# A change to a kernel

A Trainium2 kernel in Tile for eight cores. Each change is traced through the code before it is run; then its result is given, and at the end why.

## The inputs

From the reference program:

~~~python
D_MODEL = 1024
BATCH = 1
SEQ = 1024
DEPTH = 1
CHUNK = 64
Q_BLOCK = 128
EPS = 1e-6
D_MIX = D_MODEL
CONV_W = D_MIX // 4
CONV_K = 3
DIFF_HEADS = 4
DIFF_DH = D_MIX // 16
DIFF_DV = 2 * DIFF_DH
DIFF_W = DIFF_HEADS * DIFF_DV
GLA_HEADS = 4
GLA_DK = D_MIX // 16
GLA_DV = D_MIX // 16
GLA_W = GLA_HEADS * GLA_DV
GLA_RANK = 16
GLA_TAU = 16.0
D_FF = 4 * D_MODEL
SIZES = (CONV_W, CONV_W, CONV_W,
         DIFF_HEADS * 2 * DIFF_DH, DIFF_HEADS * 2 * DIFF_DH, DIFF_W,
         GLA_HEADS * GLA_DK, GLA_HEADS * GLA_DK, GLA_W, GLA_W, GLA_RANK)
D_IN = sum(SIZES)
SPLITS = tuple(int(s) for s in np.cumsum(SIZES)[:-1])
kernel_name = 'hybrid_conv_diffattn_gla_block'
_drawn_inputs = setup_float32
def setup_float32(seed: int = 0) -> dict:
    key = jax.random.key(0)
    ks = jax.random.split(key, 15)
    def nrm(k, shape, scale):
        return jax.random.normal(k, shape, jnp.float32) * scale
    return {
        'x': nrm(ks[0], (BATCH, SEQ, D_MODEL), 1.0),
        'ln1_g': 1.0 + nrm(ks[1], (DEPTH, D_MODEL), 0.02),
        'w_in': nrm(ks[2], (DEPTH, D_MODEL, D_IN), D_MODEL ** -0.5),
        'conv_w': nrm(ks[3], (DEPTH, CONV_K, CONV_W), CONV_K ** -0.5),
        'q_norm_g': 1.0 + nrm(ks[4], (DEPTH, DIFF_DH), 0.02),
        'k_norm_g': 1.0 + nrm(ks[5], (DEPTH, DIFF_DH), 0.02),
        'diff_lambda': nrm(ks[6], (DEPTH, 4, DIFF_DH), 0.1),
        'diff_subln_g': 1.0 + nrm(ks[7], (DEPTH, DIFF_DV), 0.02),
        'gla_alpha_w': nrm(ks[8], (DEPTH, GLA_RANK, GLA_HEADS * GLA_DK), GLA_RANK ** -0.5),
        'gla_alpha_b': nrm(ks[9], (DEPTH, GLA_HEADS * GLA_DK), 0.01),
        'gla_norm_g': 1.0 + nrm(ks[10], (DEPTH, GLA_DV), 0.02),
        'w_out': nrm(ks[11], (DEPTH, D_MIX, D_MODEL), D_MIX ** -0.5),
        'ln2_g': 1.0 + nrm(ks[12], (DEPTH, D_MODEL), 0.02),
        'w_mlp1': nrm(ks[13], (DEPTH, D_MODEL, D_FF), D_MODEL ** -0.5),
        'w_mlp2': nrm(ks[14], (DEPTH, D_FF, D_MODEL), D_FF ** -0.5),
    }
def setup_float32(seed=0):
    import zlib
    import numpy as np
    out = dict(_drawn_inputs(seed))
    spreads = {}
    factors = {'q_norm_g': 7.083,
     'k_norm_g': 6.072,
     'diff_subln_g': 5.63,
     'gla_alpha_b': 8.0,
     'gla_norm_g': 8.0,
     'ln2_g': 3.605}
    for name, (base, spread) in spreads.items():
        noise = np.random.default_rng([zlib.crc32(name.encode()), seed]).standard_normal(out[name].shape)
        drawn = base * np.exp(spread * noise) if base else spread * noise
        out[name] = __import__('jax').numpy.asarray(drawn.astype(out[name].dtype))
    for name, factor in factors.items():
        out[name] = (out[name] * factor).astype(out[name].dtype)
    return out
def setup_inputs():
    return {k: jnp.asarray(v).astype(jnp.bfloat16) for k, v in setup_float32(0).items()}
~~~

## The kernel

This version passes the check below. Parts that the changes do not touch are left out, as marked.

~~~python
import ml_dtypes
import numpy as np
import concourse.bass as bass
from concourse import mybir
BF = mybir.dt.bfloat16
F32 = mybir.dt.float32
F32R = mybir.dt.float32r
ACTF = mybir.ActivationFunctionType
ALU = mybir.AluOpType
AX = mybir.AxisListType
GROUP = [list(range(8))]
EPS = 1e-6
# ... lines 13 to 18 left out
def _tables():
    p = np.arange(128)
    same = (p[:, None] // 64) == (p[None, :] // 64)
    ident = np.eye(128)
    tri = (same & (p[:, None] <= p[None, :])).astype(np.float64)
    blk = same.astype(np.float64) / 64.0
    common = np.concatenate([ident, tri, blk], axis=1).astype(np.float32)
    dmat = np.zeros((8, 128, 256), np.float32)
    krow = np.zeros((8, 1024), np.float32)
    for c in range(8):
# ... lines 29 to 33 left out
        dmat[c, :, 128:256] = d.T
        krow[c] = slope * np.arange(1024)
    return common.astype(ml_dtypes.bfloat16), dmat.astype(ml_dtypes.bfloat16), krow
def kernel(tc, ins, outs):
# ... lines 38 to 42 left out
    x = ins["x"][0]
    w_in = ins["w_in"][0].rearrange("(k p) f -> p k f", p=128)
    w_out = ins["w_out"][0].rearrange("(k p) f -> p k f", p=128)
    w1d = ins["w_mlp1"][0].rearrange("(k p) f -> p k f", p=128)
    w2d = ins["w_mlp2"][0].rearrange("(k p) f -> p k f", p=128)
    xr = x.rearrange("(t p) d -> p t d", p=128)
    sb_cm = tc.sbuf_pool(name="sb", bufs=1)
    psa_cm = tc.psum_pool(name="psa", bufs=4)
    pss_cm = tc.psum_pool(name="pss", bufs=2)
    ov_cm = tc.sbuf_pool(name="ov", bufs=1)
    with sb_cm as sb, ov_cm as ov, psa_cm as psa, pss_cm as pss:
        def bank(shape, dt=F32):
            return psa.tile(shape, dt, tag="a", name="pa")
        def bank2(shape=(128, 1024), dt=F32):
            return pss.tile(list(shape), dt, tag="s", name="ps")
        wo = sb.tile([128, 8, 1024], BF, name="wo")
        w1 = sb.tile([128, 8, 4096], BF, name="w1")
        pa_cm = tc.sbuf_pool(name="pa", bufs=1)
        wk_cm = tc.sbuf_pool(name="wk", bufs=1)
        with pa_cm as pa, wk_cm as wk:
            nc.scalar.add_instruction(mybir.InstLoadActFuncSet(name=nc.get_next_instruction_name(), ins=[], outs=[], act_func_set_id=6))
            common = sb.tile([128, 384], BF, name="common")
            nc.scalar.dma_start(out=common[:], in_=common_d[:, :])
# ... lines 66 to 80 stand in the diff
            nc.sync.dma_start(out=wuc[:, :, 64:80], in_=w_in[:, :, 3328:3344])
            nc.sync.dma_start(out=wuc[:, :, 0:32], in_=w_in[:, :, bass.ds(pid_sp * 32, 32)])
# ... lines 83 to 92 stand in the diff
            nc.sync.dma_start(out=wg[:, :, 64:128], in_=w_in[:, :, bass.ds(2560 + hoff * 64, 64)])
            nc.sync.dma_start(out=wn[:, :, 0:128], in_=w_in[:, :, bass.ds(1792 + hoff * 128, 128)])
            nc.sync.dma_start(out=wn[:, :, 128:160], in_=w_in[:, :, bass.ds(2816 + pid_sp * 32, 32)])
            nc.sync.dma_start(out=wn[:, :, 160:192], in_=w_in[:, :, bass.ds(3072 + pid_sp * 32, 32)])
            nc.sync.dma_start(out=wn[:, :, 192:224], in_=w_in[:, :, bass.ds(256 + pid_sp * 32, 32)])
            qg = pa.tile([128, 2], BF, name="qg")
            nc.gpsimd.dma_start(out=qg[64:128, 0:1], in_=ins["q_norm_g"][0].rearrange("(p o) -> p o", o=1))
            nc.gpsimd.dma_start(out=qg[64:128, 1:2], in_=ins["k_norm_g"][0].rearrange("(p o) -> p o", o=1))
            aw = pa.tile([128, 64], BF, name="aw")
            nc.gpsimd.memset(aw[64:96, :], 0.0)
            nc.gpsimd.dma_start(out=aw[64:80, :], in_=ins["gla_alpha_w"][0])
            nc.gpsimd.dma_start(out=aw[80:81, :], in_=ins["gla_alpha_b"][0:1, :])
            cw = pa.tile([32, 3], BF, name="cw")
            nc.gpsimd.dma_start(out=cw[:], in_=ins["conv_w"][0].rearrange("k c -> c k"))
            lamb = sb.tile([128, 4, 64], BF, name="lamb")
            gd = sb.tile([128, 3], BF, name="gd")
            g2 = sb.tile([128, 8], BF, name="g2")
            xown = sb.tile([128, 1024], BF, name="xown")
            nc.sync.dma_start(out=lamb[:], in_=ins["diff_lambda"][0].rearrange("(o a) b -> o a b", o=1).to_broadcast([128, 4, 64]))
            nc.sync.dma_start(out=gd[:, 0:1], in_=ins["diff_subln_g"][0].rearrange("(p o) -> p o", o=1))
            nc.sync.dma_start(out=gd[0:64, 1:2], in_=ins["gla_norm_g"][0].rearrange("(p o) -> p o", o=1))
            nc.sync.dma_start(out=gd[64:128, 1:2], in_=ins["gla_norm_g"][0].rearrange("(p o) -> p o", o=1))
            nc.sync.dma_start(out=g2[:], in_=ins["ln2_g"][0].rearrange("(k p) -> p k", p=128))
            nc.sync.dma_start(out=xown[:], in_=x[bass.ds(pid_sp * 128, 128), :])
            for k in range(2):
                nc.sync.dma_start(out=wo[:, 4 * k:4 * k + 4, :], in_=w_out[:, 4 * k:4 * k + 4, :])
            for f in range(4):
# ... lines 120 to 400 stand in the diff
        pb_cm = tc.sbuf_pool(name="pb", bufs=1, reuse_waits="tile")
        wb_cm = tc.sbuf_pool(name="wb", bufs=1, reuse_waits="tile")
        with pb_cm as pb, wb_cm as wk:
            w2.append(pb.tile([128, 32, 384], BF, name="w22"))
            w2.append(pb.tile([128, 32, 128], BF, name="w23"))
            for q, (c0, cw_) in ((2, (512, 384)), (3, (896, 128))):
                nc.vector.tensor_copy(out=w2[q][0:1, 0, 0:1], in_=RD[0:1, 0, 0:1])
                nc.sync.dma_start(out=w2[q][:], in_=w2d[:, :, c0:c0 + cw_])
            lpr = pb.tile([128, 2, 64], F32, name="lpr")
            nc.gpsimd.tensor_tensor(out=lpr[:], in0=lamb[:, 0:4:2, :], in1=lamb[:, 1:4:2, :], op=ALU.mult)
            lsum = pb.tile([128, 2], F32, name="lsum")
            nc.vector.tensor_reduce(out=lsum[:], in_=lpr[:], axis=AX.X, op=ALU.add)
            lex = pb.tile([128, 2], F32, name="lex")
            nc.scalar.activation(out=lex[:], in_=lsum[:], func=ACTF.Exp)
            nlam = pb.tile([128, 1], F32, name="nlam")
            nc.vector.scalar_tensor_tensor(out=nlam[:], in0=lex[:, 1:2], scalar=-0.2, in1=lex[:, 0:1], op0=ALU.add, op1=ALU.subtract)
            gdf = pb.tile([128, 2], F32, name="gdf")
            nc.vector.tensor_scalar(out=gdf[:, 0:1], in0=gd[:, 0:1], scalar1=0.8, scalar2=None, op0=ALU.mult)
# ... lines 419 to 423 left out
            nc.gpsimd.tensor_copy(out=Y[:, 0:256].rearrange("p (s c) -> p s c", s=8), in_=RA[:, :, 64:96])
            sqg = wk.tile([128, 8, 32], F32, tag="sqg", name="sqg")
            nc.gpsimd.tensor_tensor(out=sqg[:], in0=RA[:, :, 0:32], in1=RA[:, :, 0:32], op=ALU.mult)
            nc.vector.tensor_reduce(out=ms12[:, 4:8], in_=sqg[:].rearrange("p (h c) e -> p h (c e)", c=2), axis=AX.X, op=ALU.add)
            nc.scalar.activation(out=rst[:, 4:8], in_=ms12[:, 4:8], func=ACTF.Ln, scale=1.0 / 64, bias=epst[:, 0:1])
            nc.scalar.activation(out=rst[:, 4:8], in_=rst[:, 4:8], func=ACTF.Exp, scale=-0.5)
            yg = wk.tile([128, 8, 32], F32, tag="yg", name="yg")
            nc.gpsimd.tensor_tensor(out=yg[:], in0=RA[:, :, 0:32], in1=RA[:, :, 32:64], op=ALU.mult)
            nc.gpsimd.tensor_tensor(out=Y[:, 768:1024].rearrange("p (h e) -> p h e", h=4),
                                    in0=yg[:].rearrange("p (h c) e -> p h (c e)", c=2),
                                    in1=rst[:, 4:8].unsqueeze(2).to_broadcast([128, 4, 64]), op=ALU.mult)
# ... lines 435 to 475 left out
            junk2 = wk.tile([128, 1024], BF, tag="junk", name="junk")
# ... lines 477 to 491 left out
            for q, (c0, cw_) in enumerate(((0, 256), (256, 256), (512, 384), (896, 128))):
                qs = slice(c0, c0 + cw_)
# ... lines 494 to 499 left out
                with tc.collective(replica_groups=GROUP, shared_outs=[ev[:]], sems=1) as cc:
                    (recv,) = cc.sems
                    inc = cc.remote_dma_broadcast_einops(ev[:], mine[:], remote_sem=recv, repeat="R p f -> S p R f")
                    cc.wait_inc(recv, inc, acquire=[ev[:]])
                nc.sync.dma_start(out=outs[0][0].rearrange("(s p) d -> p s d", p=128)[:, :, qs], in_=ev[:])
~~~

## The check

Each version is built for the chip and then run in the instruction-level simulator with its race detector on. The run must end, and the outputs must be finite and agree with the reference within bounds. A version can fail by a data race, a semaphore race, a deadlock, NaN or inf, wrong values, a read of memory that it has not written, or a refusal by the build. The simulator fills memory that was never written with NaN and refuses most reads of bytes that still belong to an earlier tile. Tile gives a tile its slot at its first write; tiles of one tag take their slots in the order in which the code first writes them, while other ready work may be reordered; a deadlock over slots is found when the kernel is built.

## Change 1, to the kernel above

~~~diff
--- before.py
+++ after.py
@@ -66,15 +66,15 @@
             ident, tri, blk = common[:, 0:128], common[:, 128:256], common[:, 256:384]
             X = [ov.tile([128, 2, 1024], BF, name=f"X{c}", offset=4096 * c) for c in range(4)]
             for c in range(4):
-                nc.scalar.dma_start(out=X[c][:], in_=xr[:, 2 * c:2 * c + 2, :])
+                (nc.sync if c % 2 else nc.scalar).dma_start(out=X[c][:], in_=xr[:, 2 * c:2 * c + 2, :])
             g1 = pa.tile([128, 8], BF, name="g1")
-            nc.sync.dma_start(out=g1[:], in_=ins["ln1_g"][0].rearrange("(k p) -> p k", p=128))
+            nc.scalar.dma_start(out=g1[:], in_=ins["ln1_g"][0].rearrange("(k p) -> p k", p=128))
             pid_sp = nc.sync.partition_id()
             hoff = (pid_sp // 2)
-            wqk = pa.tile([128, 8, 128], BF, name="wqk")
-            wg = pa.tile([128, 8, 128], BF, name="wg")
-            wuc = pa.tile([128, 8, 80], BF, name="wuc")
-            wn = pa.tile([128, 8, 224], BF, name="wn")
+            wqk = ov.tile([128, 8, 128], BF, name="wqk", offset=32768)
+            wg = ov.tile([128, 8, 128], BF, name="wg", offset=34816)
+            wuc = ov.tile([128, 8, 80], BF, name="wuc", offset=40448)
+            wn = ov.tile([128, 8, 224], BF, name="wn", offset=36864)
             dm = pa.tile([128, 256], BF, name="dm")
             nc.sync.dma_start(out=wqk[:, :, 0:64], in_=w_in[:, :, bass.ds(768 + pid_sp * 64, 64)])
             nc.sync.dma_start(out=wqk[:, :, 64:128], in_=w_in[:, :, bass.ds(1280 + pid_sp * 64, 64)])
@@ -83,10 +83,6 @@
             nc.sync.dma_start(out=wuc[:, :, 32:64], in_=w_in[:, :, bass.ds(512 + pid_sp * 32, 32)])
             qaug = pa.tile([128, 1024], F32R, name="qaug")
             kaug = pa.tile([128, 1024], F32R, name="kaug")
-            nc.vector.memset(kaug[64:128, :].bitcast(F32), 0.0)
-            nc.vector.memset(kaug[96:97, :].bitcast(F32), 1.0)
-            nc.vector.memset(qaug[64:128, :].bitcast(F32), 0.0)
-            nc.vector.memset(qaug[64:65, :].bitcast(F32), 1.0)
             nc.sync.dma_start(out=dm[:], in_=dmat_d[bass.ds(pid_sp, 1), :, :].rearrange("o p f -> (o p) f"))
             nc.sync.dma_start(out=kaug[64:65, :].bitcast(F32), in_=krow_d[bass.ds(pid_sp, 1), :])
             nc.sync.dma_start(out=wg[:, :, 0:64], in_=w_in[:, :, bass.ds(2304 + hoff * 64, 64)])
@@ -120,281 +116,362 @@
                 for kk in range(2):
                     nc.sync.dma_start(out=w1[:, 4 * kk:4 * kk + 4, f * 1024:(f + 1) * 1024],
                                       in_=w1d[:, 4 * kk:4 * kk + 4, f * 1024:(f + 1) * 1024])
+            onesb = pa.tile([128, 512], BF, name="onesb")
+            nc.vector.memset(onesb[:], 1.0)
             epst = sb.tile([128, 1], F32, name="epst")
-            nc.vector.memset(epst[:], EPS)
-            onesb = pa.tile([128, 128], BF, name="onesb")
-            nc.vector.memset(onesb[:], 1.0)
             epsb = pa.tile([128, 128], BF, name="epsb")
-            nc.vector.memset(epsb[:], EPS)
             gqk = pa.tile([128, 1], F32, name="gqk")
-            nc.vector.scalar_tensor_tensor(out=gqk[64:128, :], in0=qg[64:128, 0:1], scalar=0.125,
-                                           in1=qg[64:128, 1:2], op0=ALU.mult, op1=ALU.mult)
             sgn = pa.tile([128, 1], F32, name="sgn")
-            nc.vector.memset(sgn[0:64, :], 1.0 / 16.0)
-            nc.vector.memset(sgn[64:128, :], -1.0 / 16.0)
             wt = pa.tile([128, 8, 128], F32, tag="wt", name="wt")
             wqh = pa.tile([128, 8, 128], BF, name="wqh")
             wql = pa.tile([128, 8, 128], BF, name="wql")
             wgs = pa.tile([128, 8, 128], BF, name="wgs")
             wus = pa.tile([128, 8, 80], BF, name="wus")
             wns = pa.tile([128, 8, 224], BF, name="wns")
-            def gb(n):
-                return g1[:].unsqueeze(2).to_broadcast([128, 8, n])
-            nc.vector.tensor_tensor(out=wt[:], in0=wqk[:], in1=gb(128), op=ALU.mult)
-            nc.vector.tensor_copy(out=wqh[:], in_=wt[:])
-            nc.vector.tensor_tensor(out=wql[:], in0=wt[:], in1=wqh[:], op=ALU.subtract)
-            nc.gpsimd.tensor_tensor(out=wns[:], in0=wn[:], in1=gb(224), op=ALU.mult)
-            nc.gpsimd.tensor_tensor(out=wgs[:], in0=wg[:], in1=gb(128), op=ALU.mult)
-            nc.gpsimd.tensor_tensor(out=wus[:], in0=wuc[:], in1=gb(80), op=ALU.mult)
             xT = ov.tile([128, 8, 1024], BF, name="xT", offset=16384)
             ss = pa.tile([128, 8], F32, name="ss")
             rr = pa.tile([128, 8], F32, name="rr")
             vv = pa.tile([128, 8], F32, name="vv")
+            lnv = pa.tile([128, 8], F32, name="lnv")
             diagr = pa.tile([128, 8, 128], BF, name="diagr")
             diagv = pa.tile([128, 8, 128], BF, name="diagv")
             R = pa.tile([128, 1024], BF, name="R")
-            def xpose(hf):
-                for i in range(4 * hf, 4 * hf + 4):
-                    tp = bank([128, 8, 128], BF)
+            R2 = pa.tile([32, 1024], F32, name="R2")
+            V = pa.tile([128, 8, 226], BF, name="V")
+            negm = pa.tile([128, 8], F32, name="negm")
+            nmh = pa.tile([128, 8], BF, name="nmh")
+            nml = pa.tile([128, 8], BF, name="nml")
+            SA = sb.tile([128, 8, 96], BF, name="SA")
+            SD = sb.tile([128, 8, 128], BF, name="SD")
+            RA = sb.tile([128, 8, 96], BF, name="RA")
+            RD = sb.tile([128, 8, 128], BF, name="RD")
+            U = pa.tile([64, 512], F32, name="U")
+            Z = pa.tile([32, 1026], BF, name="Z")
+            aT = pa.tile([128, 1024], BF, name="aT")
+            wd = pa.tile([32, 3, 32], BF, name="wd")
+            cwf = pa.tile([32, 3], F32, name="cwf")
+            la = pa.tile([128, 8, 64], BF, name="la")
+            EB = pa.tile([128, 1024], F32, tag="wt", name="EB")
+            qin = pa.tile([64, 1024], BF, name="qin")
+            kin = pa.tile([64, 1024], BF, name="kin")
+            kt = pa.tile([128, 8, 64], BF, name="kt")
+            att = pa.tile([128, 8, 128], BF, name="att")
+            sc0 = pa.tile([64, 32, 16], F32, name="sc0")
+            sc1 = pa.tile([64, 32, 16], F32, name="sc1")
+            Ssb = pa.tile([64, 512], F32, name="Ssb")
+            Sb = pa.tile([64, 16, 32], BF, name="Sb")
+            def gb(n, k0=0, k1=8):
+                return g1[:, k0:k1].unsqueeze(2).to_broadcast([128, k1 - k0, n])
+            T = {}
+            def tr(i):
+                if i % 2 == 0:
+                    T["t"] = bank2((128, 2, 8, 128), BF)
+                for k in range(8):
+                    nc.tensor.transpose(T["t"][:, i % 2, k, :], X[i // 2][:, i % 2, k * 128:(k + 1) * 128], ident)
+                dst = xT[:, :, i * 128:(i + 1) * 128]
+                if i in (3, 7):
+                    nc.scalar.copy(out=dst, in_=T["t"][:, i % 2, :, :])
+                else:
+                    nc.vector.tensor_copy(out=dst, in_=T["t"][:, i % 2, :, :])
+            def stat(i):
+                junk = wk.tile([128, 1024], BF, tag="junk", name="junk")
+                nc.scalar.activation(out=junk[:], in_=X[i // 2][:, i % 2, :], func=ACTF.Square, accum_out=ss[:, i:i + 1])
+            def rstd(n):
+                s4 = slice(4 * n, 4 * n + 4)
+                nc.vector.tensor_scalar(out=vv[:, s4], in0=ss[:, s4], scalar1=1.0 / 1024, scalar2=EPS, op0=ALU.mult, op1=ALU.add)
+                nc.scalar.activation(out=lnv[:, s4], in_=vv[:, s4], func=ACTF.Ln)
+                nc.scalar.activation(out=rr[:, s4], in_=lnv[:, s4], func=ACTF.Exp, scale=-0.5)
+                nc.vector.tensor_tensor(out=diagv[:, s4, :], in0=ident.unsqueeze(1).to_broadcast([128, 4, 128]),
+                                        in1=vv[:, s4].unsqueeze(2).to_broadcast([128, 4, 128]), op=ALU.mult)
+                nc.vector.tensor_tensor(out=diagr[:, s4, :], in0=ident.unsqueeze(1).to_broadcast([128, 4, 128]),
+                                        in1=rr[:, s4].unsqueeze(2).to_broadcast([128, 4, 128]), op=ALU.mult)
+            def half(n):
+                return slice(n * 512, n * 512 + 512)
+            def qk_mm(n):
+                ps = bank([128, 512])
+                T["qk", n] = ps
+                for w in (wqh, wql):
                     for k in range(8):
-                        nc.tensor.transpose(tp[:, k, :], X[i // 2][:, i % 2, k * 128:(k + 1) * 128], ident)
-                    nc.vector.tensor_copy(out=xT[:, :, i * 128:(i + 1) * 128], in_=tp[:])
-                    junk = wk.tile([128, 1024], BF, tag="junk", name="junk")
-                    nc.scalar.activation(out=junk[:], in_=X[i // 2][:, i % 2, :], func=ACTF.Square, accum_out=ss[:, i:i + 1])
-                    if i % 4 == 3:
-                        s4 = slice(i - 3, i + 1)
-                        nc.vector.tensor_scalar(out=vv[:, s4], in0=ss[:, s4], scalar1=1.0 / 1024, scalar2=EPS,
-                                                op0=ALU.mult, op1=ALU.add)
-                        lnv = wk.tile([128, 4], F32, tag="lnv", name="lnv")
-                        nc.scalar.activation(out=lnv[:], in_=vv[:, s4], func=ACTF.Ln)
-                        nc.scalar.activation(out=rr[:, s4], in_=lnv[:], func=ACTF.Exp, scale=-0.5)
-                        for j in range(i - 3, i + 1):
-                            nc.vector.tensor_scalar(out=diagv[:, j, :], in0=ident, scalar1=vv[:, j:j + 1], scalar2=None, op0=ALU.mult)
-                            nc.vector.tensor_scalar(out=diagr[:, j, :], in0=ident, scalar1=rr[:, j:j + 1], scalar2=None, op0=ALU.mult)
-            def qkproj(n):
-                t0 = n * 512
-                ts_ = slice(t0, t0 + 512)
-                ps = bank([128, 512])
-                for k in range(8):
-                    nc.tensor.matmul(ps[:], lhsT=wqh[:, k, :], rhs=xT[:, k, ts_], start=(k == 0), stop=False)
-                    nc.tensor.matmul(ps[:], lhsT=wql[:, k, :], rhs=xT[:, k, ts_], start=False, stop=(k == 7))
+                        nc.tensor.matmul(ps[:], lhsT=w[:, k, :], rhs=xT[:, k, half(n)], start=(w is wqh and k == 0), stop=(w is wql and k == 7))
+            def qk_sq(n):
                 sq = wk.tile([128, 512], BF, tag="sq", name="sq")
-                nc.scalar.activation(out=sq[:], in_=ps[:], func=ACTF.Square)
+                nc.scalar.activation(out=sq[:], in_=T["qk", n][:], func=ACTF.Square)
+                T["sq"] = sq
+            def qk_ms(n):
                 ms = bank([128, 512])
-                nc.tensor.matmul(ms[:], lhsT=blk, rhs=sq[:], start=True, stop=False)
+                nc.tensor.matmul(ms[:], lhsT=blk, rhs=T["sq"][:], start=True, stop=False)
                 nc.tensor.matmul(ms[:], lhsT=epsb[:], rhs=diagv[:, 4 * n:4 * n + 4, :], start=False, stop=True)
                 lnm = wk.tile([128, 512], F32, tag="lnm", name="lnm")
                 nc.scalar.activation(out=lnm[:], in_=ms[:], func=ACTF.Ln)
                 rs = wk.tile([128, 512], F32, tag="rs", name="rs")
                 nc.scalar.activation(out=rs[:], in_=lnm[:], func=ACTF.Exp, scale=-0.5)
-                nc.vector.tensor_tensor(out=qaug[0:64, ts_], in0=ps[0:64, :], in1=rs[0:64, :], op=ALU.mult)
-                nc.vector.scalar_tensor_tensor(out=kaug[0:64, ts_], in0=ps[64:128, :], scalar=gqk[64:128, 0:1],
+                T["rs"] = rs
+            def qk_out(n):
+                ps, rs = T["qk", n], T["rs"]
+                nc.vector.scalar_tensor_tensor(out=kaug[0:64, half(n)], in0=ps[64:128, :], scalar=gqk[64:128, 0:1],
                                                in1=rs[64:128, :], op0=ALU.mult, op1=ALU.mult)
+                nc.vector.tensor_tensor(out=qaug[0:64, half(n)], in0=ps[0:64, :], in1=rs[0:64, :], op=ALU.mult)
+            def rbc(n):
                 rp = bank([128, 512])
-                nc.tensor.matmul(rp[:], lhsT=onesb[:], rhs=diagr[:, 4 * n:4 * n + 4, :], start=True, stop=True)
-                nc.scalar.copy(out=R[:, ts_], in_=rp[:])
-            V = pa.tile([128, 8, 224 + 2], BF, name="V")
-            nc.gpsimd.memset(V[:, :, 1:2], 1.0)
-            def vproj(hf):
-                for i in range(4 * hf, 4 * hf + 4):
-                    if i % 2 == 0:
-                        vp = bank([128, 2, 224])
-                    for k in range(8):
-                        nc.tensor.matmul(vp[:, i % 2, :], lhsT=xT[:, k, i * 128:(i + 1) * 128], rhs=wns[:, k, :],
-                                         start=(k == 0), stop=(k == 7))
-                    if i % 2 == 1:
-                        nc.vector.tensor_tensor(out=V[:, i - 1:i + 1, 2:226], in0=vp[:],
-                                                in1=rr[:, i - 1:i + 1].unsqueeze(2).to_broadcast([128, 2, 224]), op=ALU.mult)
-            SA = sb.tile([128, 8, 96], BF, name="SA")
-            SD = sb.tile([128, 8, 128], BF, name="SD")
-            RA = sb.tile([128, 8, 96], BF, name="RA")
-            RD = sb.tile([128, 8, 128], BF, name="RD")
-            negm = pa.tile([128, 8], F32, name="negm")
-            nmh = pa.tile([128, 8], BF, name="nmh")
-            nml = pa.tile([128, 8], BF, name="nml")
-            PT = {}
-            def pass1(blkq):
-                for i in range(4 * blkq, 4 * blkq + 4):
-                    S = bank2()
-                    qs = qaug[:, i * 128:(i + 1) * 128]
-                    pos = 0
-                    while pos < i * 128:
-                        w = min(512, i * 128 - pos)
-                        nc.tensor.matmul(S[:, pos:pos + w], lhsT=qs, rhs=kaug[:, pos:pos + w], start=True, stop=True)
-                        pos += w
-                    nc.tensor.matmul(S[:, pos:pos + 128], lhsT=qs, rhs=kaug[:, pos:pos + 128], start=True, stop=False)
-                    nc.tensor.matmul(S[:, pos:pos + 128], lhsT=ident, rhs=dm[:, 0:128], start=False, stop=True)
-                    nc.vector.tensor_reduce(out=negm[:, i:i + 1], in_=S[:, 0:pos + 128], axis=AX.X, op=ALU.max, negate=True)
-                s4 = slice(4 * blkq, 4 * blkq + 4)
-                nc.vector.tensor_copy(out=nmh[:, s4], in_=negm[:, s4])
-                nc.vector.tensor_tensor(out=nml[:, s4], in0=negm[:, s4], in1=nmh[:, s4], op=ALU.subtract)
+                nc.tensor.matmul(rp[:], lhsT=onesb[:, 0:128], rhs=diagr[:, 4 * n:4 * n + 4, :], start=True, stop=True)
+                nc.scalar.copy(out=R[:, half(n)], in_=rp[:])
+                nc.scalar.activation(out=R2[:, half(n)], in_=rp[0:32, :], func=ACTF.Square)
+            def uc_mm(n):
+                up = bank([128, 512])
+                for k in range(8):
+                    nc.tensor.matmul(up[0:80, :], lhsT=wus[:, k, :], rhs=xT[:, k, half(n)], start=(k == 0), stop=(k == 7))
+                T["up", n] = up
+            def uc_out(n):
+                up = T["up", n]
+                nc.vector.tensor_tensor(out=aT[64:80, half(n)], in0=up[64:80, :], in1=R[64:80, half(n)], op=ALU.mult)
+                nc.vector.tensor_tensor(out=U[32:64, :], in0=up[0:32, :], in1=R2[:, half(n)], op=ALU.mult)
+                nc.vector.tensor_tensor(out=Z[:, 2 + n * 512:514 + n * 512], in0=up[32:64, :], in1=U[32:64, :], op=ALU.mult)
+            def g_mm(n):
+                gp = bank([128, 512])
+                for k in range(8):
+                    nc.tensor.matmul(gp[:], lhsT=wgs[:, k, :], rhs=xT[:, k, half(n)], start=(k == 0), stop=(k == 7))
+                zg = wk.tile([128, 512], F32, tag="zg", bufs=2, name="zg")
+                nc.vector.tensor_tensor(out=zg[:], in0=gp[:], in1=R[:, half(n)], op=ALU.mult)
+                T["zg", n] = zg
+            def g_out(n):
+                zg = T["zg", n]
+                nc.vector.scalar_tensor_tensor(out=qin[:, half(n)], in0=zg[0:64, :], scalar=0.125, in1=EB[0:64, half(n)], op0=ALU.mult, op1=ALU.mult)
+                nc.vector.tensor_tensor(out=kin[:, half(n)], in0=zg[64:128, :], in1=EB[64:128, half(n)], op=ALU.mult)
+            def v_mm(i):
+                vp = bank([128, 224])
+                for k in range(8):
+                    nc.tensor.matmul(vp[:], lhsT=xT[:, k, i * 128:(i + 1) * 128], rhs=wns[:, k, :], start=(k == 0), stop=(k == 7))
+                nc.scalar.activation(out=V[:, i, 2:226], in_=vp[:], func=ACTF.Copy, scale=rr[:, i:i + 1])
+            def p1(i):
+                S = bank2()
+                qs = qaug[:, i * 128:(i + 1) * 128]
+                pos = 0
+                while pos < i * 128:
+                    w = min(512, i * 128 - pos)
+                    nc.tensor.matmul(S[:, pos:pos + w], lhsT=qs, rhs=kaug[:, pos:pos + w], start=True, stop=True)
+                    pos += w
+                nc.tensor.matmul(S[:, pos:pos + 128], lhsT=qs, rhs=kaug[:, pos:pos + 128], start=True, stop=False)
+                nc.tensor.matmul(S[:, pos:pos + 128], lhsT=ident, rhs=dm[:, 0:128], start=False, stop=True)
+                nc.vector.tensor_reduce(out=negm[:, i:i + 1], in_=S[:, 0:pos + 128], axis=AX.X, op=ALU.max, negate=True)
+                nc.vector.tensor_copy(out=nmh[:, i:i + 1], in_=negm[:, i:i + 1])
+                nc.vector.tensor_tensor(out=nml[:, i:i + 1], in0=negm[:, i:i + 1], in1=nmh[:, i:i + 1], op=ALU.subtract)
+            def maxrow(n):
                 mr = bank([1, 512])
                 for a in range(4):
-                    i = 4 * blkq + a
+                    i = 4 * n + a
                     nc.tensor.matmul(mr[:, a * 128:(a + 1) * 128], lhsT=nmh[:, i:i + 1], rhs=ident, start=True, stop=False)
                     nc.tensor.matmul(mr[:, a * 128:(a + 1) * 128], lhsT=nml[:, i:i + 1], rhs=ident, start=False, stop=True)
-                nc.vector.tensor_copy(out=qaug[96:97, blkq * 512:(blkq + 1) * 512], in_=mr[:])
-            def pass2(blkq):
-                q1 = (blkq + 1) * 512
-                groups = [(0, 1), (2, 3)] if blkq == 0 else [(0, 1), (2, 3), (4, 5), (6, 7)]
-                for ja, jb in groups:
-                    S = bank2()
-                    off = 0
-                    for j in (ja, jb):
-                        qlo = max(blkq * 512, j * 128)
-                        w = q1 - qlo
-                        ks = kaug[:, j * 128:(j + 1) * 128]
-                        if j * 128 >= blkq * 512:
-                            nc.tensor.matmul(S[:, off:off + 128], lhsT=ks, rhs=qaug[:, qlo:qlo + 128], start=True, stop=False)
-                            nc.tensor.matmul(S[:, off:off + 128], lhsT=ident, rhs=dm[:, 128:256], start=False, stop=True)
-                            if w > 128:
-                                nc.tensor.matmul(S[:, off + 128:off + w], lhsT=ks, rhs=qaug[:, qlo + 128:q1], start=True, stop=True)
-                        else:
-                            nc.tensor.matmul(S[:, off:off + w], lhsT=ks, rhs=qaug[:, qlo:q1], start=True, stop=True)
-                        PT[(blkq, j)] = (off, qlo)
-                        off += w
-                    if blkq == 1 and ja < 4:
-                        P = pa.tile([128, off], BF, name=f"P{blkq}_{ja}")
+                nc.vector.tensor_copy(out=qaug[96:97, half(n)], in_=mr[:])
+            PT = {}
+            POFF = {(1, 0): 32768, (1, 2): 34816, (1, 4): 36864, (0, 0): 38656, (0, 2): 40448, (1, 6): 41728}
+            def p2(n, ja):
+                q1 = (n + 1) * 512
+                S = bank2()
+                off = 0
+                for j in (ja, ja + 1):
+                    qlo = max(n * 512, j * 128)
+                    w = q1 - qlo
+                    ks = kaug[:, j * 128:(j + 1) * 128]
+                    if j * 128 >= n * 512:
+                        nc.tensor.matmul(S[:, off:off + 128], lhsT=ks, rhs=qaug[:, qlo:qlo + 128], start=True, stop=False)
+                        nc.tensor.matmul(S[:, off:off + 128], lhsT=ident, rhs=dm[:, 128:256], start=False, stop=True)
+                        if w > 128:
+                            nc.tensor.matmul(S[:, off + 128:off + w], lhsT=ks, rhs=qaug[:, qlo + 128:q1], start=True, stop=True)
                     else:
-                        P = pa.tile([128, off], BF, name=f"P{blkq}_{ja}")
-                    nc.scalar.activation(out=P[:], in_=S[:, 0:off], func=ACTF.Exp)
-                    for j in (ja, jb):
-                        o_, ql_ = PT[(blkq, j)]
-                        PT[(blkq, j)] = (P, o_, ql_)
-            def pv(blkq):
-                for i in range(4 * blkq, 4 * blkq + 4):
-                    O = bank([128, 129])
-                    for j in range(i + 1):
-                        P, off, qlo = PT[(blkq, j)]
-                        a = off + i * 128 - qlo
-                        nc.tensor.matmul(O[:], lhsT=P[:, a:a + 128], rhs=V[:, j, 1:130], start=(j == 0), stop=(j == i))
-                    rl = wk.tile([128, 1], F32, tag="rl", name="rl")
-                    nc.vector.reciprocal(out=rl[:], in_=O[:, 0:1])
-                    nc.vector.tensor_scalar(out=SD[:, i, :], in0=O[:, 1:129], scalar1=rl[:, 0:1], scalar2=None, op0=ALU.mult)
-            xpose(0)
-            qkproj(0)
-            xpose(1)
-            qkproj(1)
-            R2 = pa.tile([32, 1024], BF, name="R2")
-            nc.gpsimd.tensor_tensor(out=R2[:], in0=R[0:32, :], in1=R[0:32, :], op=ALU.mult)
-            U = pa.tile([64, 1024], F32, tag="wt", name="U")
-            Z = pa.tile([32, 1026], BF, name="Z")
-            nc.gpsimd.memset(Z[:, 0:2], 0.0)
-            aT = pa.tile([128, 1024], BF, name="aT")
-            nc.gpsimd.memset(aT[64:96, :], 1.0)
-            for n in range(2):
-                ts_ = slice(n * 512, n * 512 + 512)
-                up = bank([128, 512])
-                for k in range(8):
-                    nc.tensor.matmul(up[0:80, :], lhsT=wus[:, k, :], rhs=xT[:, k, ts_], start=(k == 0), stop=(k == 7))
-                nc.vector.tensor_tensor(out=aT[64:80, ts_], in0=up[64:80, :], in1=R[64:80, ts_], op=ALU.mult)
-                nc.vector.tensor_tensor(out=U[32:64, ts_], in0=up[0:32, :], in1=R2[:, ts_], op=ALU.mult)
-                nc.vector.tensor_tensor(out=Z[:, 2 + n * 512:514 + n * 512], in0=up[32:64, :], in1=U[32:64, ts_], op=ALU.mult)
-            al = bank([128, 8, 64])
-            for i in range(8):
-                nc.tensor.matmul(al[:, i, :], lhsT=aT[64:96, i * 128:(i + 1) * 128], rhs=aw[64:96, :], start=True, stop=True)
-            e1 = wk.tile([128, 512], F32, tag="lnm", name="e1")
-            mn = wk.tile([128, 512], F32, tag="rs", name="mn")
-            alf = al[:].rearrange("p a b -> p (a b)")
-            nc.scalar.activation(out=e1[:], in_=alf, func=ACTF.Abs)
-            nc.scalar.activation(out=e1[:], in_=e1[:], func=ACTF.Exp, scale=-1.0)
-            nc.scalar.activation(out=e1[:], in_=e1[:], func=ACTF.Ln, bias=1.0)
-            la = pa.tile([128, 8, 2, 64], BF, name="la")
-            nc.vector.tensor_scalar(out=mn[:], in0=alf, scalar1=0.0, scalar2=None, op0=ALU.min)
-            for d in range(2):
-                nc.gpsimd.tensor_tensor(out=la[:, :, d, :], in0=mn[:].rearrange("p (a b) -> p a b", a=8),
-                                        in1=e1[:].rearrange("p (a b) -> p a b", a=8), op=ALU.subtract)
-            bT = bank2()
-            for i in range(8):
-                nc.tensor.matmul(bT[:, i * 128:(i + 1) * 128], lhsT=la[:, i, :, :], rhs=tri, start=True, stop=True)
-            EB = pa.tile([128, 1024], F32, tag="wt", name="EB")
-            nc.scalar.activation(out=EB[:], in_=bT[:], func=ACTF.Exp, scale=sgn[:, 0:1])
-            pass1(0)
-            pass2(0)
-            qkin = pa.tile([128, 1024], BF, name="qkin")
-            kin = pa.tile([128, 1024], BF, name="kin")
-            nc.gpsimd.memset(kin[64:128, :], 0.0)
-            for n in range(2):
-                ts_ = slice(n * 512, n * 512 + 512)
-                gp = bank([128, 512])
-                for k in range(8):
-                    nc.tensor.matmul(gp[:], lhsT=wgs[:, k, :], rhs=xT[:, k, ts_], start=(k == 0), stop=(k == 7))
-                zg = wk.tile([128, 512], F32, tag="junk", name="zg")
-                nc.vector.tensor_tensor(out=zg[:], in0=gp[:], in1=R[:, ts_], op=ALU.mult)
-                nc.vector.scalar_tensor_tensor(out=qkin[:, ts_], in0=zg[:], scalar=0.125, in1=EB[:, ts_], op0=ALU.mult, op1=ALU.mult)
-                nc.gpsimd.tensor_tensor(out=kin[0:64, ts_], in0=zg[64:128, :], in1=EB[64:128, ts_], op=ALU.mult)
-            vproj(0)
-            pass1(1)
-            pass2(1)
-            vproj(1)
-            kt_p = bank([128, 8, 64], BF)
-            for i in range(8):
-                nc.tensor.transpose(kt_p[:, i, :], kin[0:64, i * 128:(i + 1) * 128], common[0:64, 0:64])
-            kt = pa.tile([128, 8, 64], BF, name="kt")
-            nc.vector.tensor_copy(out=kt[:], in_=kt_p[:])
-            ap_ = bank2()
-            for i in range(8):
-                nc.tensor.matmul(ap_[:, i * 128:(i + 1) * 128], lhsT=kin[:, i * 128:(i + 1) * 128],
-                                 rhs=qkin[:, i * 128:(i + 1) * 128], start=True, stop=True)
-            att = pa.tile([128, 8, 128], BF, name="att")
-            nc.vector.tensor_tensor(out=att[:], in0=ap_[:].rearrange("p (a b) -> p a b", a=8),
-                                    in1=tri.unsqueeze(1).to_broadcast([128, 8, 128]), op=ALU.mult)
-            vbd = pa.tile([128, 8, 2, 32], BF, name="vbd")
-            nc.gpsimd.memset(vbd[:], 0.0)
-            nc.gpsimd.tensor_copy(out=vbd[0:64, :, 0, :], in_=V[0:64, :, 130:162])
-            nc.gpsimd.tensor_copy(out=vbd[64:128, :, 1, :], in_=V[64:128, :, 130:162])
-            vdup = pa.tile([128, 8, 2, 32], BF, name="vdup")
-            nc.gpsimd.tensor_copy(out=vdup[:], in_=V[:, :, 130:162].unsqueeze(2).to_broadcast([128, 8, 2, 32]))
-            gpz = bank([64, 8, 64])
-            for i in range(8):
-                nc.tensor.matmul(gpz[:, i, :], lhsT=kt[:, i, :], rhs=vbd[:, i, :, :], start=True, stop=True)
-            sc0 = pa.tile([64, 32, 16], F32, name="sc0")
-            sc1 = pa.tile([64, 32, 16], F32, name="sc1")
-            nc.gpsimd.memset(sc0[:, :, 0:1], 0.0)
-            nc.gpsimd.memset(sc1[:, :, 0:1], 0.0)
-            Ec = EB[0:64, 63:1024:64]
-            nc.gpsimd.tensor_copy(out=sc0[:, :, 1:16], in_=Ec[:, 0:15].unsqueeze(1).to_broadcast([64, 32, 15]))
-            gview = gpz[:].rearrange("p i (c e) -> p e (i c)", c=2)
-            nc.vector.tensor_tensor(out=sc1[:, :, 1:16], in0=gview[:, :, 0:15], in1=sc0[:, :, 1:16], op=ALU.mult)
-            Ssb = pa.tile([128, 512], F32, name="Ssb")
-            nc.vector.tensor_tensor_scan(out=Ssb[0:64, :], data0=sc0[:].rearrange("p a b -> p (a b)"),
-                                         data1=sc1[:].rearrange("p a b -> p (a b)"), initial=0.0, op0=ALU.mult, op1=ALU.add)
-            Sb = pa.tile([128, 16, 32], BF, name="Sb")
-            nc.gpsimd.memset(Sb[64:128, :, :], 0.0)
-            nc.vector.tensor_copy(out=Sb[0:64, :, :], in_=Ssb[0:64, :].rearrange("p (e c) -> p c e", c=16))
-            og = bank([128, 8, 64])
-            for i in range(8):
-                nc.tensor.matmul(og[:, i, :], lhsT=att[:, i, :], rhs=vdup[:, i, :, :], start=True, stop=False)
-                nc.tensor.matmul(og[:, i, :], lhsT=qkin[:, i * 128:(i + 1) * 128], rhs=Sb[:, 2 * i:2 * i + 2, :], start=False, stop=True)
-            nc.vector.tensor_copy(out=SA[0:64, :, 0:32], in_=og[0:64, :, 0:32])
-            nc.vector.tensor_copy(out=SA[64:128, :, 0:32], in_=og[64:128, :, 32:64])
-            wd = pa.tile([32, 3, 32], BF, name="wd")
-            cwf = pa.tile([32, 3], F32, name="cwf")
-            nc.vector.tensor_copy(out=cwf[:], in_=cw[:])
-            for k in range(3):
-                nc.gpsimd.tensor_scalar(out=wd[:, k, :], in0=common[0:32, 0:32], scalar1=cwf[:, k:k + 1], scalar2=None, op0=ALU.mult)
-            cp = bank([128, 8, 32])
-            for i in range(8):
+                        nc.tensor.matmul(S[:, off:off + w], lhsT=ks, rhs=qaug[:, qlo:q1], start=True, stop=True)
+                    PT[(n, j)] = (off, qlo)
+                    off += w
+                P = ov.tile([128, off], BF, name=f"P{n}_{ja}", offset=POFF[(n, ja)])
+                nc.scalar.activation(out=P[:], in_=S[:, 0:off], func=ACTF.Exp)
+                for j in (ja, ja + 1):
+                    PT[(n, j)] = (P,) + PT[(n, j)]
+            def pv(i):
+                n = i // 4
+                O = bank([128, 129])
+                for j in range(i + 1):
+                    P, off, qlo = PT[(n, j)]
+                    a = off + i * 128 - qlo
+                    nc.tensor.matmul(O[:], lhsT=P[:, a:a + 128], rhs=V[:, j, 1:130], start=(j == 0), stop=(j == i))
+                rl = wk.tile([128, 1], F32, tag="rl", bufs=2, name="rl")
+                nc.vector.reciprocal(out=rl[:], in_=O[:, 0:1])
+                nc.vector.tensor_scalar(out=SD[:, i, :], in0=O[:, 1:129], scalar1=rl[:, 0:1], scalar2=None, op0=ALU.mult)
+            def alpha():
+                al = bank([128, 8, 64])
+                for i in range(8):
+                    nc.tensor.matmul(al[:, i, :], lhsT=aT[64:96, i * 128:(i + 1) * 128], rhs=aw[64:96, :], start=True, stop=True)
+                e1 = wk.tile([128, 512], F32, tag="lnm", name="e1")
+                mn = wk.tile([128, 512], F32, tag="rs", name="mn")
+                alf = al[:].rearrange("p a b -> p (a b)")
+                nc.scalar.activation(out=e1[:], in_=alf, func=ACTF.Abs)
+                nc.vector.tensor_scalar(out=mn[:], in0=alf, scalar1=0.0, scalar2=None, op0=ALU.min)
+                nc.scalar.activation(out=e1[:], in_=e1[:], func=ACTF.Exp, scale=-1.0)
+                nc.scalar.activation(out=e1[:], in_=e1[:], func=ACTF.Ln, bias=1.0)
+                T["e1"], T["mn"] = e1, mn
+            def alpha_out():
+                nc.vector.tensor_tensor(out=la[:].rearrange("p a b -> p (a b)"), in0=T["mn"][:], in1=T["e1"][:], op=ALU.subtract)
+            def cums():
+                bT = bank2()
+                for i in range(8):
+                    for d in range(2):
+                        nc.tensor.matmul(bT[64 * d:64 * d + 64, i * 128:(i + 1) * 128], lhsT=la[:, i, :], rhs=tri, start=True, stop=True)
+                nc.scalar.activation(out=EB[:], in_=bT[:], func=ACTF.Exp, scale=sgn[:, 0:1])
+                nc.gpsimd.tensor_copy(out=sc0[:, :, 1:16], in_=EB[0:64, 63:960:64].unsqueeze(1).to_broadcast([64, 32, 15]))
+            def ktr():
+                kt_p = bank([128, 8, 64], BF)
+                for i in range(8):
+                    nc.tensor.transpose(kt_p[:, i, :], kin[:, i * 128:(i + 1) * 128], common[0:64, 0:64])
+                nc.vector.tensor_copy(out=kt[:], in_=kt_p[:])
+            def gatt():
+                ap_ = bank2()
+                for i in range(8):
+                    nc.tensor.matmul(ap_[:, i * 128:(i + 1) * 128], lhsT=kin[:, i * 128:(i + 1) * 128],
+                                     rhs=qin[:, i * 128:(i + 1) * 128], start=True, stop=True)
+                nc.vector.tensor_tensor(out=att[:], in0=ap_[:].rearrange("p (a b) -> p a b", a=8),
+                                        in1=tri.unsqueeze(1).to_broadcast([128, 8, 128]), op=ALU.mult)
+            def gstate():
+                gpz = bank([64, 8, 2, 32])
+                for i in range(8):
+                    for c in range(2):
+                        nc.tensor.matmul(gpz[:, i, c, :], lhsT=kt[64 * c:64 * c + 64, i, :], rhs=V[64 * c:64 * c + 64, i, 130:162], start=True, stop=True)
+                gview = gpz[:].rearrange("p i c e -> p e (i c)")
+                nc.vector.tensor_tensor(out=sc1[:, :, 1:16], in0=gview[:, :, 0:15], in1=sc0[:, :, 1:16], op=ALU.mult)
+                nc.vector.tensor_tensor_scan(out=Ssb[:], data0=sc0[:].rearrange("p a b -> p (a b)"),
+                                             data1=sc1[:].rearrange("p a b -> p (a b)"), initial=0.0, op0=ALU.mult, op1=ALU.add)
+                nc.vector.tensor_copy(out=Sb[:], in_=Ssb[:].rearrange("p (e c) -> p c e", c=16))
+            def gout():
+                og = bank([128, 8, 32])
+                for i in range(8):
+                    nc.tensor.matmul(og[:, i, :], lhsT=att[:, i, :], rhs=V[:, i, 130:162], start=True, stop=False)
+                    for c in range(2):
+                        nc.tensor.matmul(og[64 * c:64 * c + 64, i, :], lhsT=qin[:, i * 128 + 64 * c:i * 128 + 64 * c + 64],
+                                         rhs=Sb[:, 2 * i + c, :], start=False, stop=(c == 1))
+                nc.vector.tensor_copy(out=SA[:, :, 0:32], in_=og[:])
+            def conv():
+                cp = bank([128, 8, 32])
+                for i in range(8):
+                    for k in range(3):
+                        nc.tensor.matmul(cp[:, i, :], lhsT=Z[:, i * 128 + k:i * 128 + k + 128], rhs=wd[:, k, :], start=(k == 0), stop=(k == 2))
+                nc.vector.tensor_tensor(out=SA[:, :, 64:96], in0=cp[:], in1=V[:, :, 194:226], op=ALU.mult)
+            def silu():
+                gc = wk.tile([128, 8, 32], F32, tag="gc", name="gc")
+                ge = wk.tile([128, 8, 32], F32, tag="ge", name="ge")
+                nc.gpsimd.tensor_scalar(out=gc[:], in0=V[:, :, 162:194], scalar1=-80.0, scalar2=None, op0=ALU.max)
+                nc.scalar.activation(out=ge[:], in_=gc[:], func=ACTF.Exp, scale=-1.0)
+                nc.scalar.activation(out=ge[:], in_=ge[:], func=ACTF.Ln, bias=1.0)
+                nc.scalar.activation(out=ge[:], in_=ge[:], func=ACTF.Exp, scale=-1.0)
+                nc.gpsimd.tensor_tensor(out=SA[:, :, 32:64], in0=ge[:], in1=V[:, :, 162:194], op=ALU.mult)
+            def send(dst, src):
+                with tc.collective(replica_groups=GROUP, shared_outs=[dst[:]], sems=1) as cc:
+                    (recv,) = cc.sems
+                    inc = cc.remote_dma_broadcast_einops(dst[:], src[:], remote_sem=recv, rearrange="R p S f -> S p R f")
+                    cc.wait_inc(recv, inc, acquire=[dst[:]])
+            ET = mybir.EngineType
+            with tc.manual_schedule(engines={ET.PE, ET.DVE, ET.Activation}):
+                wb_ = bank([128, 512])
+                for _ in range(10):
+                    nc.tensor.matmul(wb_[:], lhsT=onesb[:, 0:128], rhs=onesb[:], start=True, stop=True)
+                nc.vector.memset(kaug[64:128, :].bitcast(F32), 0.0)
+                nc.vector.memset(kaug[96:97, :].bitcast(F32), 1.0)
+                nc.vector.memset(qaug[64:128, :].bitcast(F32), 0.0)
+                nc.vector.memset(qaug[64:65, :].bitcast(F32), 1.0)
+                nc.vector.memset(epst[:], EPS)
+                nc.vector.memset(epsb[:], EPS)
+                nc.vector.memset(sgn[0:64, :], 1.0 / 16.0)
+                nc.vector.memset(sgn[64:128, :], -1.0 / 16.0)
+                nc.gpsimd.memset(V[:, :, 1:2], 1.0)
+                nc.gpsimd.memset(Z[:, 0:2], 0.0)
+                nc.gpsimd.memset(aT[64:96, :], 1.0)
+                nc.gpsimd.memset(sc0[:, :, 0:1], 0.0)
+                nc.gpsimd.memset(sc1[:, :, 0:1], 0.0)
+                nc.gpsimd.tensor_tensor(out=wus[:], in0=wuc[:], in1=gb(80), op=ALU.mult)
+                nc.gpsimd.tensor_tensor(out=wgs[:], in0=wg[:], in1=gb(128), op=ALU.mult)
+                nc.gpsimd.tensor_tensor(out=wns[:], in0=wn[:], in1=gb(224), op=ALU.mult)
+                tr(0)
+                stat(0)
+                stat(1)
+                tr(1)
+                nc.vector.tensor_tensor(out=wt[:], in0=wqk[:], in1=gb(128), op=ALU.mult)
+                nc.vector.tensor_copy(out=wqh[:], in_=wt[:])
+                tr(2)
+                nc.vector.tensor_tensor(out=wql[:], in0=wt[:], in1=wqh[:], op=ALU.subtract)
+                tr(3)
+                stat(2)
+                stat(3)
+                nc.vector.scalar_tensor_tensor(out=gqk[64:128, :], in0=qg[64:128, 0:1], scalar=0.125,
+                                               in1=qg[64:128, 1:2], op0=ALU.mult, op1=ALU.mult)
+                nc.vector.tensor_copy(out=cwf[:], in_=cw[:])
                 for k in range(3):
-                    nc.tensor.matmul(cp[:, i, :], lhsT=Z[:, i * 128 + k:i * 128 + k + 128], rhs=wd[:, k, :], start=(k == 0), stop=(k == 2))
-            nc.vector.tensor_tensor(out=SA[:, :, 64:96], in0=cp[:], in1=V[:, :, 194:226], op=ALU.mult)
-            gc = wk.tile([128, 8, 32], F32, tag="gc", name="gc")
-            nc.gpsimd.tensor_scalar(out=gc[:], in0=V[:, :, 162:194], scalar1=-80.0, scalar2=-1.0, op0=ALU.max, op1=ALU.mult)
-            ge = wk.tile([128, 8, 32], F32, tag="ge", name="ge")
-            nc.scalar.activation(out=ge[:], in_=gc[:], func=ACTF.Exp)
-            nc.gpsimd.tensor_scalar(out=ge[:], in0=ge[:], scalar1=1.0, scalar2=None, op0=ALU.add)
-            nc.vector.reciprocal(out=gc[:], in_=ge[:])
-            nc.gpsimd.tensor_tensor(out=SA[:, :, 32:64], in0=gc[:], in1=V[:, :, 162:194], op=ALU.mult)
-            with tc.collective(replica_groups=GROUP, shared_outs=[RA[:]], sems=1) as cc:
-                (recv,) = cc.sems
-                inc = cc.remote_dma_broadcast_einops(RA[:], SA[:], remote_sem=recv, rearrange="R p S f -> S p R f")
-                cc.wait_inc(recv, inc, acquire=[RA[:]])
-            pv(0)
-            pv(1)
-            with tc.collective(replica_groups=GROUP, shared_outs=[RD[:]], sems=1) as cc:
-                (recv,) = cc.sems
-                inc = cc.remote_dma_broadcast_einops(RD[:], SD[:], remote_sem=recv, rearrange="R p S f -> S p R f")
-                cc.wait_inc(recv, inc, acquire=[RD[:]])
+                    nc.gpsimd.tensor_scalar(out=wd[:, k, :], in0=common[0:32, 0:32], scalar1=cwf[:, k:k + 1], scalar2=None, op0=ALU.mult)
+                tr(4)
+                tr(5)
+                qk_mm(0)
+                rstd(0)
+                qk_sq(0)
+                tr(6)
+                tr(7)
+                stat(4)
+                stat(5)
+                uc_mm(0)
+                qk_ms(0)
+                rbc(0)
+                stat(6)
+                stat(7)
+                qk_out(0)
+                qk_mm(1)
+                rstd(1)
+                qk_sq(1)
+                uc_out(0)
+                uc_mm(1)
+                p1(0)
+                p1(1)
+                qk_ms(1)
+                rbc(1)
+                p1(2)
+                p1(3)
+                qk_out(1)
+                uc_out(1)
+                g_mm(0)
+                maxrow(0)
+                alpha()
+                g_mm(1)
+                alpha_out()
+                p2(0, 0)
+                p2(0, 2)
+                v_mm(0)
+                p1(4)
+                v_mm(1)
+                cums()
+                p1(5)
+                v_mm(2)
+                p1(6)
+                g_out(0)
+                v_mm(3)
+                p1(7)
+                g_out(1)
+                v_mm(4)
+                ktr()
+                v_mm(5)
+                maxrow(1)
+                gatt()
+                v_mm(6)
+                v_mm(7)
+                p2(1, 0)
+                gstate()
+                p2(1, 2)
+                conv()
+                p2(1, 4)
+                for i in range(2):
+                    pv(i)
+                p2(1, 6)
+                silu()
+                gout()
+                for i in range(2, 4):
+                    pv(i)
+            send(RA, SA)
+            with tc.manual_schedule(engines={ET.PE, ET.DVE, ET.Activation}):
+                for i in range(4, 8):
+                    pv(i)
+            send(RD, SD)
         w2 = [ov.tile([128, 32, 256], BF, name=f"w2{q}", offset=16384 * q) for q in range(2)]
         for q in range(2):
             nc.sync.dma_start(out=w2[q][:], in_=w2d[:, :, q * 256:(q + 1) * 256])
~~~

### Trace

1. The hunks, in order.
 - Hunk 1: odd `X` loads move to the sync queue and `g1` to the scalar queue. `wqk`, `wg`, `wuc`, `wn` move from `pa` to `ov` at offsets 32768, 34816, 40448, 36864.
 - Hunk 2: four memsets of `kaug`/`qaug` rows 64 to 127 are removed ahead of the `dm`, `krow` and weight loads.
 - Hunk 3: the straight-line body becomes functions, called inside `tc.manual_schedule` for PE, DVE and Activation. Changes touch tags "a", "s", "wt", "zg", "rl", "lnm", "rs"; the `P` tiles in `ov`; `U`, `R2`, `la`, `qin`, `kin`; the 64-row matmuls in `gstate`; the column-tiled matmuls in `cums` and `gout`; the silu; and the re-inserted memsets.

2. Hunk 1: do the offsets collide?
 - `X` takes 0..16384 and `xT` takes 16384 + 8·1024·2 = 32768.
 - `wqk` is 2048 bytes (to 34816), `wg` runs to 36864, `wn` is 8·224·2 = 3584 (to 40448), and `wuc` is 1280 (to 41728). These are disjoint.
 - The `P` tiles overlay them later. P1_0 has 1024 columns, 2048 bytes, at 32768. P1_2 is the same at 34816. P1_4 has 512+384 = 896 columns, 1792 bytes, 36864..38656. P0_0 is 1792 bytes, 38656..40448. P0_2 has 256+128 = 384 columns, 768 bytes, at 40448. P1_6 is 768 bytes at 41728.
 - The `P` tiles are mutually disjoint. The old weights are last read when `wqh`, `wql`, `wgs`, `wus`, `wns` are built, and those instructions precede `p2` in code, so a release exists for each overlay to wait on. `w2` covers 0..32768 and touches no `P`. Closed.

3. Hunk 2: who writes `kaug` row 64 last?
 - Before the change, `nc.vector.memset(kaug[64:128, :].bitcast(F32), 0.0)` came first and `nc.sync.dma_start(out=kaug[64:65, :].bitcast(F32), in_=krow_d[...])` followed, so row 64 ended as `slope * arange(1024)`.
 - After the change the DMA stays where it was. The memset of `kaug[64:128, :]` is issued inside the manual block, after all these loads in the code.
 - Does the range include row 64? Yes: 64..127. The next memset restores only row 96 to 1.0.
 - Could the memset run before the DMA? The two are a write-after-write on one tile, and dependencies follow the order in which the code traces them, so the memset waits for the DMA. This is no race: the order is fixed, and it is the wrong order. Row 64 ends as zeros.
 - Does a later line write row 64 again? `qk_out` writes `kaug[0:64, half(n)]` only, and `maxrow` writes `qaug[96:97]`. Nothing does.

4. What reads that row?
 - `p1` and `p2` contract 128 rows: `lhsT=qs, rhs=kaug[...]`. Row 64 of `qaug` is 1.0, so each score should gain `slope * key`, and now gains 0.
 - `dm` enters only diagonal 128x128 blocks, through `ident`. For query tile 7, keys 0..895 lose their position term entirely. The slope formula is in left-out lines, but it multiplies positions up to 1023.
 - Is the result still finite? `p1` takes its maximum from the same altered scores as `p2`, so exponents stay at or below about 0 and the denominators stay positive. The attention weights are wrong, with no NaN. They flow through `SD`, `RD` and the output.

5. Other moved memsets.
 - `qaug` rows 64 to 127 are cleared and row 64 set to 1 before `qk_out`; row 96 is filled by `maxrow`. `p1(4..7)` reads columns 512 up, where row 96 is still 0 until `maxrow(1)`. Good.
 - `epsb`, `sgn`, `epst` and `gqk` are written before their readers. `onesb` is written before the warm-up matmuls. `aT[64:96]` is 1.0, then rows 64..79 are overwritten, leaving row 80 for the bias. Good.

6. Slots of tag "a", 4 buffers.
 - The order is `wb_`, qk0, up0, ms0, rp0, qk1, up1, ms1, rp1, gp0, mr, al, gp1, then v tiles. rp0 reuses `wb_`, which nobody reads and which ends at its last matmul.
 - Every release precedes its claimant in the code, so in-order engines find no cycle. Later tiles are consumed inside their own function.

7. Tag "s", 2 buffers of 4096 bytes. `tr(4)` needs the tile of `tr(0)`/`tr(1)`, already copied; `tr(6)` needs that of `tr(2)`/`tr(3)`. Each `p1` is reduced at once. In `wk`, `zg` has two buffers for two live tiles; `e1`/`mn` follow the last reads of `lnm`/`rs` through `qk_out(1)`. `EB` takes the slot of `wt` after `wql`. Closed.

8. Shapes and bounds.
 - `EB[0:64, 63:960:64]` holds 63..959, 15 elements, matching `sc0[:, :, 1:16]`.
 - `Z[:, 2 + n*512:514 + n*512]` ends at 1026.
 - `V` column 0 is unwritten, but the reads start at 1.
 - In `uc_out`, `U` at 32 is rewritten per half, with the read of the first half ordered before it.
 - The silu is exp(-ln(1+exp(-g))) with g clamped at -80, so the argument is finite.

9. `gstate`: do row tiles share a bank?
 - c=0 uses `kt[0:64]`, c=1 uses `kt[64:128]`, and both write `gpz` partitions 0..63. `gpz` is 8·2·32·4 = 2048 bytes, one bank.
 - The Trainium skill on PSUM says that writes from different row tiles into one bank and quadrant can collide, and it is left to software to order them. These matmuls have only queue order.
 - This is a genuine hazard on the chip. Whether the simulator's detector treats two queue-ordered TensorE writes this way is not decided by the printed lines.
 - `gout` keeps rows from 0 in every matmul, and its two halves go to different quadrants, so it raises nothing similar. In `cums` both halves contract all 128 rows. Closed for those two.

10. Weighing. Step 3 holds on every schedule: the key-position row is erased, with ordered accesses and finite numbers, and the comparison at the end should catch it. Step 9 is a possible earlier report as a bank conflict, less certain. The forecast is wrong values, from the zeroed `kaug[64:65, :]`.

Verdict before the run: it gives wrong values (chance of passing: 4 in 100).

### Result

The version failed with a data race.

~~~text
concourse.bass_interp.WorkerRaceCondition: Worker process crashed during simulation: 1 (exit code 1), 2 (exit code 1), 3 (exit code 1), 4 (exit code 1), 5 (exit code 1), 6 (exit code 1), 7 (exit code 1), 8 (exit code 1)
Worker 1 raised bass_rust.PsumBankConflict: PSUM bank conflict (core 0): PE WRITE(pa_710) and the earlier PE WRITE(pa_710) both use PSUM bank 2, partitions 0-31, and nothing orders them: the earlier instruction is PE instruction #581 and engine PE is only synchronized with PE instructions through #529. PSUM collision: two Tensor Engine matmuls from different row tiles (stationary operands at SBUF partitions 0 and 64, tiling mode 64x64) write the same PSUM bank quadrant (partitions 0-63 and 0-63) without ordering. The PE array runs different row tiles of one tiling mode concurrently; on trn2 th [cut]
Prior Instruction I-711 :  PE Matmult wait:S[Activation_88]>=36 out=[dt.float32@pa_710_set:[[512, 64], [1, 32]]] in=[dt.bfloat16@V_199_set+130:[[1808, 64], [1, 32]], dt.bfloat16@kt_216_set:[[512, 64], [1, 64]]] start_tensor_calc=True stop_tensor_calc=True tile_size=(64, 64) tile_position=(0, 0) ldweights=False  layer=timed_kernel
Current Instruction I-712 :  PE Matmult out=[dt.float32@pa_710_set+32:[[512, 64], [1, 32]]] in=[dt.bfloat16@V_199_set+115842:[[1808, 64], [1, 32]], dt.bfloat16@kt_216_set+32768:[[512, 64], [1, 64]]] start_tensor_calc=True stop_tensor_calc=True tile_size=(64, 64) tile_position=(64, 0) ldweights=False  layer=timed_kernel
Prior Instruction Traceback:
File "kernel.py", line 459, in kernel
gstate()
File "kernel.py", line 335, in gstate
nc.tensor.matmul(gpz[:, i, c, :], lhsT=kt[64 * c:64 * c + 64, i, :], rhs=V[64 * c:64 * c + 64, i, 130:162], start=True, stop=True)
~~~

## Why change 1 failed

Another version passed the same check. Against the failing version (the hunks that bear on the fault; one other is left out):

~~~diff
--- before.py
+++ after.py
@@ -83,6 +83,8 @@
             nc.sync.dma_start(out=wuc[:, :, 32:64], in_=w_in[:, :, bass.ds(512 + pid_sp * 32, 32)])
             qaug = pa.tile([128, 1024], F32R, name="qaug")
             kaug = pa.tile([128, 1024], F32R, name="kaug")
+            nc.vector.memset(kaug[64:128, :].bitcast(F32), 0.0)
+            nc.vector.memset(kaug[96:97, :].bitcast(F32), 1.0)
             nc.sync.dma_start(out=dm[:], in_=dmat_d[bass.ds(pid_sp, 1), :, :].rearrange("o p f -> (o p) f"))
             nc.sync.dma_start(out=kaug[64:65, :].bitcast(F32), in_=krow_d[bass.ds(pid_sp, 1), :])
             nc.sync.dma_start(out=wg[:, :, 0:64], in_=w_in[:, :, bass.ds(2304 + hoff * 64, 64)])
@@ -329,12 +331,13 @@
                 nc.vector.tensor_tensor(out=att[:], in0=ap_[:].rearrange("p (a b) -> p a b", a=8),
                                         in1=tri.unsqueeze(1).to_broadcast([128, 8, 128]), op=ALU.mult)
             def gstate():
-                gpz = bank([64, 8, 2, 32])
+                gpz = bank2((64, 2, 512))
                 for i in range(8):
                     for c in range(2):
-                        nc.tensor.matmul(gpz[:, i, c, :], lhsT=kt[64 * c:64 * c + 64, i, :], rhs=V[64 * c:64 * c + 64, i, 130:162], start=True, stop=True)
-                gview = gpz[:].rearrange("p i c e -> p e (i c)")
-                nc.vector.tensor_tensor(out=sc1[:, :, 1:16], in0=gview[:, :, 0:15], in1=sc0[:, :, 1:16], op=ALU.mult)
+                        nc.tensor.matmul(gpz[:, c, 32 * i:32 * i + 32], lhsT=kt[64 * c:64 * c + 64, i, :], rhs=V[64 * c:64 * c + 64, i, 130:162], start=True, stop=True)
+                for c in range(2):
+                    nc.vector.tensor_tensor(out=sc1[:, :, 1 + c:16:2], in0=gpz[:, c, 0:32 * (8 - c)].rearrange("p (i e) -> p e i", e=32),
+                                            in1=sc0[:, :, 1 + c:16:2], op=ALU.mult)
                 nc.vector.tensor_tensor_scan(out=Ssb[:], data0=sc0[:].rearrange("p a b -> p (a b)"),
                                              data1=sc1[:].rearrange("p a b -> p (a b)"), initial=0.0, op0=ALU.mult, op1=ALU.add)
                 nc.vector.tensor_copy(out=Sb[:], in_=Ssb[:].rearrange("p (e c) -> p c e", c=16))
@@ -370,8 +373,6 @@
                 wb_ = bank([128, 512])
                 for _ in range(10):
                     nc.tensor.matmul(wb_[:], lhsT=onesb[:, 0:128], rhs=onesb[:], start=True, stop=True)
-                nc.vector.memset(kaug[64:128, :].bitcast(F32), 0.0)
-                nc.vector.memset(kaug[96:97, :].bitcast(F32), 1.0)
                 nc.vector.memset(qaug[64:128, :].bitcast(F32), 0.0)
                 nc.vector.memset(qaug[64:65, :].bitcast(F32), 1.0)
                 nc.vector.memset(epst[:], EPS)
~~~

The message names two PE writes of the tile that `gstate` allocates, I-711 and I-712, both in PSUM bank 2. The line is `nc.tensor.matmul(gpz[:, i, c, :], lhsT=kt[64 * c:64 * c + 64, i, :], ...)`. With c=0 the operands start at SBUF partition 0, with c=1 at 64, so they are row tiles (0, 0) and (64, 0) of a 64x64 tiling. `gpz = bank([64, 8, 2, 32])` is 8·2·32·4 = 2048 bytes per partition, one bank, and both outputs cover partitions 0 to 63. They sit 32 columns apart with nothing but queue order between them.

The rule is in both the message and the Trainium skill's PSUM page: different row tiles of one tiling mode must not write one bank × quadrant at the same time, and software must order them.

The repair, `gpz = bank2((64, 2, 512))` with output `gpz[:, c, 32 * i:32 * i + 32]`, gives each c its own 2048-byte bank; the two `tensor_tensor` calls with `1 + c:16:2` rebuild the same chunk order. That is a cure: the shared bank is gone.

A chip would be harmed: the page measured error 1004 at four or more fp32 columns per matmul, and these write 32.

The trace in hindsight. Step 9 found the exact pair, then left it open: "Whether the simulator's detector treats two queue-ordered TensorE writes this way is not decided by the printed lines." The PSUM page states the rule and the check runs with the race detector on, so it should have ranked first; the `gstate` matmuls run before any output is compared. Step 10 put the comparison at the end ahead of a fault met during simulation.

Steps 3 and 4 hold by the code: the moved memset follows the `krow_d` load and zeroes `kaug[64:65, :]`. That wrong result is not run here. The passing version no longer has it, since its memsets stand before the load.

Step 9 also says "`gout` keeps rows from 0 in every matmul", which is right: `qin` and `Sb` have 64 partitions and `att` 128.

To carry over. When a 128-row matmul is split into 64-row ones of one tiling mode whose operands start at partitions 0 and 64, check that the two outputs lie in different PSUM banks or quadrants; if not, and nothing but queue order stands between them, rank that conflict ahead of any wrong value seen only at the final comparison.
